# A change to a kernel

A Trainium2 kernel in raw Bass. Each change is traced through the code before it is run; then its result is given, and at the end why.

## The inputs

From the reference program:

~~~python
D_MODEL = 1024
BATCH = 1
SEQ = 256
DEPTH = 1
CHUNK = 64
D_MIX = D_MODEL
N_GROUPS = 4
GROUP_W = D_MIX // N_GROUPS
HEAD_DIM = 64
FOX_HEADS = GROUP_W // HEAD_DIM
FOX_DH = HEAD_DIM
Q_BLOCK = 128
FOX_BIAS_INIT = 2.0
GDN_HEADS = GROUP_W // HEAD_DIM
GDN_DK = HEAD_DIM
GDN_DV = HEAD_DIM
GDN_CONV = 4
HG_HEADS = GROUP_W // HEAD_DIM
HG_DK = HEAD_DIM
HG_DV = HEAD_DIM
HG_KW = HG_HEADS * HG_DK
GLA_HEADS = GROUP_W // HEAD_DIM
GLA_DV = HEAD_DIM
GLA_DK = HEAD_DIM // 2
GLA_KW = GLA_HEADS * GLA_DK
GLA_RANK = 16
GLA_NORM = 16.0
LA_BLOCK = 16
D_FF = ((8 * D_MODEL // 3 + 255) // 256) * 256
FFN_CONV = 3
EPS = 1e-6
IN_SIZES = (
    3 * GROUP_W, FOX_HEADS,
    3 * GROUP_W, GDN_HEADS, GDN_HEADS, GROUP_W,
    HG_KW, HG_KW, GROUP_W, GROUP_W,
    2 * GLA_KW, GROUP_W, GLA_RANK, GROUP_W,
)
IN_COLS = sum(IN_SIZES)
DEPTH_2 = 2
N_A_LAYERS = DEPTH_2 // 2
N_B_LAYERS = DEPTH_2 - N_A_LAYERS
CONV_WIDTH = 3
N_HEADS = 8
HEAD_DIM_2 = D_MODEL // (2 * N_HEADS)
def setup_inputs(seed=0):
    out = dict(first_inputs(seed))
    for name, value in second_inputs(seed + 1).items():
        if name != "x":
            out[name + "_2"] = value
    return out
def setup_inputs(seed=0):
    import zlib
    import numpy as np
    out = dict(_drawn_inputs(seed))
    spreads = {}
    factors = {'fox_b_f': 67.952, 'gla_b_gk': 3.324, 'ffn_conv_b': 2.87, 'g_pre_ple_2': 4.64}
    for name, (base, spread) in spreads.items():
        noise = np.random.default_rng([zlib.crc32(name.encode()), seed]).standard_normal(out[name].shape)
        drawn = base * np.exp(spread * noise) if base else spread * noise
        out[name] = jnp.asarray(drawn.astype(out[name].dtype))
    for name, factor in factors.items():
        out[name] = (out[name] * factor).astype(out[name].dtype)
    return out
~~~

## The kernel

This version passes the check below. Parts that the changes do not touch are left out, as marked.

~~~python
import math
from contextlib import ExitStack
import numpy as np
import concourse.bass as bass
from concourse import mybir
F = mybir.dt.float32
R = mybir.dt.float32r
I32 = mybir.dt.int32
ALU = mybir.AluOpType
ACT = mybir.ActivationFunctionType
AX = mybir.AxisListType.X
P = 128
# ... lines 13 to 15 left out
KC = D // P
# ... lines 17 to 24 left out
HEADS = 4
DH = 64
CHUNK = 64
GROUP = 256
TABLES = "natural_log_exp_and_others"
STEP = {}
N_BLOCKS = 0
for _name, _n in (("mix_in", 15), ("mix_out", 4), ("ffn0", 3 * PAIRS), ("sc_in", 12), ("sc_out", 4),
                  ("ffn1", 3 * PAIRS), ("ple_proj0", 1), ("ple_gate0", 4), ("att", 12), ("att_out", 4), ("ffn2", 3 * PAIRS), ("ple_proj1", 1), ("ple_gate1", 4)):
    STEP[_name] = N_BLOCKS
    N_BLOCKS += _n
W_IN = {"fox_q": 0, "fox_k": 256, "fox_v": 512, "fox_f": 768, "gdn_q": 772, "gdn_k": 1028, "gdn_v": 1284,
        "gdn_b": 1540, "gdn_a": 1544, "gdn_z": 1548, "hg_q": 1804, "hg_f": 2060, "hg_i": 2316,
        "hg_g": 2572, "gla_qk": 2828, "gla_v": 3084, "gla_gk": 3340, "gla_g": 3356}
MIX_ORDER = ("small", "gdn_q", "gdn_k", "gdn_v", "hg_q", "fox_q", "fox_k", "fox_v", "hg_f", "gla_qk",
             "hg_i", "gla_v", "gdn_z", "hg_g", "gla_g")
BLOCK_OF = {n: i for i, n in enumerate(MIX_ORDER)}
CHANNEL_MAJOR = ("gdn_q", "gdn_k", "gdn_v", "hg_q", "gla_qk")
TOKM = {n: i for i, n in enumerate(("fox_q", "fox_k", "fox_v", "hg_f", "hg_i", "gla_v", "gdn_z", "hg_g", "gla_g"))}
SMALL = 28
MASKS = ("e1", "e2", "e4", "e8", "e16", "e32", "e64", "after", "tri", "ones", "tri_again",
         "fox_add", "gdn_add", "eye", "blk_tri", "blk_after", "ind0", "ind1", "same", "packed0", "packed1", "packed2", "packed3",
# ... lines 47 to 52 stand in the diff
                  ("sc_conv", 24), ("gdn_conv", 24), ("ffn_conv0", 3 * 2 * FT), ("ffn_bias", 2 * FT),
                  ("ffn_conv1", 3 * 2 * FT), ("ffn_conv2", 3 * 2 * FT)):
    PC[_name] = N_PC
    N_PC += _n
ROW, N_ROW = {}, 0
for _name, _n in (("fox_b_f", 4), ("gdn_dt", 4), ("gdn_a_log", 4), ("fox_on", 64),
                  ("gdn_on", 64), ("hg_on", 64), ("gla_on", 64), ("b_gk", 128), ("lambda", 256)):
    ROW[_name] = N_ROW
    N_ROW += _n
PREP = ("norm1", "norm2", "pre_mix0", "pre_ffn0", "pre_ple0", "kv", "pre_ffn1", "pre_ple1")
ATT_ORDER = (("k", 0), ("k", 1), ("q", 0), ("q", 1), ("k", 2), ("q", 2), ("v", 0), ("k", 3), ("q", 3),
             ("v", 1), ("v", 2), ("v", 3))
ATT_BANK = (4, 5, 7, 1, 5, 4, 5, 4, 5, 4, 5, 4)
T_PARTS = 5
WIDE = 1 + 2 * (PAIRS - 3)
SC_WIDE = 9
SC_BANKS = ((4, 5, 6), (0, 2, 4), (6, 0, 2), (0, 4, 6))
# ... lines 70 to 76 stand in the diff
    "gdn_by_dve": ("gdn_sums", "gdn_normed"),
    "fox_by_dve": ("fox_sums", "fox_normed"),
    "decay_by_act": ("decay",),
    "grams": ("decay_logs", "qk_gram"),
    "bias_by_act": ("bias_rows", "lambda_exps"),
    "bias_by_pe": ("bias_by_head",),
    "constants": ("eps_set", "ones_set", "zeros"),
}
SUMS_OF_ROW = [3, 3, 4, 4, 3, 4, 4, 4]
LED = (3, 5, 6)
SIX_FIRST = (6, 0, 1, 2, 3, 4, 5, 7)
SQUARES_OF_POST = [5, 5, 3, 5, 5, 5]
SUMS_OF_POST = [2, 1, 0, 2, 1, 2]
N_HEADS = 8
LAMBDA_INIT = 0.8 - 0.6 * math.exp(-0.3)
N_DIST = 384
BIAS_ROWS = 33
def build(nc, weights, small_in, x_in, masks_in, ident_in, channel_in, row_in, w_gk_in, p_in, table_in,
          onehot_in, last_gain_in, out):
# ... lines 96 to 98 left out
    with ExitStack() as ctx:
        sems = {}
        def sem(name):
            if name not in sems:
                sems[name] = ctx.enter_context(nc.semaphore(name))
            return sems[name]
# ... lines 105 to 130 left out
        arena_store = sb("arena", [P, ARENA])
        arena = {"at": 0, "n": 0}
# ... lines 133 to 145 left out
        masks = place([P, len(MASKS), P])
        level_masks = rounded("level_masks", [P, N_LEVEL_MASKS, P], 0)
# ... lines 148 to 157 left out
        gd = place([P, TT, HEADS])
# ... lines 159 to 259 left out
        def mask(name):
            if MASK[name] < N_LEVEL_MASKS:
                return level_masks[:, MASK[name], :].bitcast(F)
            return masks[:, MASK[name], :]
        def packed(lv):
            at = (MASK["packed0"] * P) + (lv + 1) * CHUNK
            return masks.rearrange("p m n -> p (m n)")[:, at:at + CHUNK]
        def block_mask(name):
            at = MASK["blocks0"] * P + ("eye", "pair_t_even", "pair_t_odd").index(name) * HALF
            return masks.rearrange("p m n -> p (m n)")[:, at:at + HALF]
# ... lines 270 to 295 left out
        def rows_of_chunk(c):
            return slice(c * CHUNK, (c + 1) * CHUNK)
# ... lines 298 to 300 left out
        QUARTERS = [slice(HALF * q, HALF * (q + 1)) for q in range(4)]
# ... lines 302 to 311 left out
        def th(v):
            return v.rearrange("p t h -> p (t h)")
# ... lines 314 to 317 left out
        def once(event):
            for group, events in ONCE.items():
                if event in events:
                    return sem(group), events.index(event) + 1
# ... lines 322 to 336 left out
        def _(sp):
            sp.dma_start(channel[:, 0:KC], channel_in[:, 0:KC]).then_inc(sem("gains_loaded"), 16)
            for b in range(4):
                sp.dma_start(x[:, 2 * b:2 * b + 2, :], x_in[:, 2 * b:2 * b + 2, :]).then_inc(sem(f"x_loaded{b}"), 16)
                quarter = slice(b * BLK // 4, (b + 1) * BLK // 4)
                sp.dma_start(raw[:, 1, quarter], weights[0][:, quarter]) \
                    .then_inc(sem(f"x_loaded{b}") if b < 3 else raw_loaded[1], 16)
                if b == 0:
                    sp.dma_start(raw[:, 0, 0:KC * SMALL], small_in).then_inc(raw_loaded[0], 16)
            for half, done in enumerate((sem("half_loaded"), raw_loaded[2])):
                part = slice(half * BLK // 2, (half + 1) * BLK // 2)
                sp.dma_start(raw[:, 2, part], weights[1][:, part]).then_inc(done, 16)
            sp.dma_start(ident[:, :], ident_in).then_inc(sem("ident_and_channel"), 16)
            sp.dma_start(channel[:, KC:N_PC], channel_in[:, KC:N_PC]).then_inc(sem("ident_and_channel"), 16)
            def weights_in(n):
                sp.wait_ge(lo_ready, n - RING + 1)
                sp.dma_start(raw[:, n % RING, :], weights[n - 1]).then_inc(raw_loaded[n % RING], 16)
            def weights_in_pieces(n):
                sp.wait_ge(lo_ready, n - RING + 1)
                for piece in range(3):
                    rows = slice(32 * piece, 32 * piece + 32)
                    sp.dma_start(raw[rows, n % RING, :], weights[n - 1][rows]).then_inc(sem("piece_loaded"), 16)
                    pieces[0] += 1
                    sp.wait_ge(sem("piece_loaded"), 16 * pieces[0])
                sp.dma_start(raw[96:P, n % RING, :], weights[n - 1][96:P]).then_inc(raw_loaded[n % RING], 16)
            pieces = [0]
# ... lines 363 to 370 stand in the diff
                weights_in_pieces(n)
            weights_in(14)
            whole = (N_BLOCKS - RING) // RING
            with sp.Fori(5, 1 + whole) as i:
                for s in range(RING):
                    sp.wait_ge(lo_ready, RING * i + (s - RING + 1))
                    sp.dma_start(raw[:, s, :], weights[bass.ds(RING * i + (s - 1), 1)].rearrange("a p n -> (a p) n")) \
                        .then_inc(raw_loaded[s], 16)
            for n in range(RING + whole * RING, N_BLOCKS):
                weights_in(n)
            for b in range(4):
                t, half = divmod(b, 2)
                sp.wait_ge(x_chunk, 7 * KC + b + 1)
                sp.dma_start(out[t * P:(t + 1) * P, half * 512:(half + 1) * 512], by_quarter[:, b, :]).then_inc(sem("stored"), 16)
            sp.wait_ge(sem("stored"), 16 * 4)
        @block.gpsimd
        def _(pool):
            own, count = sem("pool_own"), [0]
            def link(ins):
# ... lines 390 to 413 left out
        def _(pe):
            def mm(o, lhs, rhs, start=True, stop=True):
                return pe.matmul(o, lhs, rhs, start=start, stop=stop)
# ... lines 417 to 419 left out
            def columns(n0, slot, bank, operand, channel_major=True, middle=(), chunks=None):
                block_ready(n0)
                a_hi, a_lo = operand
                for f in range(2):
# ... lines 424 to 426 left out
                    for k in range(KC):
                        if chunks is not None and f == 0:
                            pe.wait_ge(lo_chunk, chunks + k)
                        if channel_major:
# ... lines 431 to 433 left out
                            mm(o, ws_hi, a_hi[:, k, :], k == 0, False)
                            mm(o, ws_hi, a_lo[:, k, :], False, False)
                            last = mm(o, ws_lo, a_hi[:, k, :], False, k == KC - 1)
                        else:
                            tok = slice(f * P, (f + 1) * P)
                            at = slice(k * 256, (k + 1) * 256)
                            ws_hi, ws_lo = w_hi[:, slot, at], w_lo[:, slot, at]
                            o = PS[:, bank, f * 256:(f + 1) * 256]
                            mm(o, a_hi[:, k, tok], ws_hi, k == 0, False)
                            mm(o, a_hi[:, k, tok], ws_lo, False, False)
                            last = mm(o, a_lo[:, k, tok], ws_hi, False, k == KC - 1)
# ... lines 445 to 512 left out
            def channel_rows(n0, slot, operand, k0, first, final, bank_of=lambda c: c // 2, signal=True, at_chunk=None,
# ... lines 514 to 516 left out
                for c in order:
# ... lines 518 to 520 left out
                    for kk in range(2):
                        at = kk * D + c * P
                        ws_hi, ws_lo = w_hi[:, slot, at:at + P], w_lo[:, slot, at:at + P]
                        add(o, ws_hi, a_hi[:, k0 + kk, :], first and kk == 0 and c % 2 == 0)
                        add(o, ws_hi, a_lo[:, k0 + kk, :])
                        last = add(o, ws_lo, a_hi[:, k0 + kk, :], False, final and kk == 1)
# ... lines 527 to 550 left out
            def mean_of_y(q):
# ... lines 552 to 561 left out
                if q == 0:
                    pe.wait_ge(sem("table_loaded"), 32)
                    mm(PS[0:N_HEADS, 6, 0:N_DIST], table, onehot).then_inc(once("bias_by_head")[0], 1)
# ... lines 565 to 576 left out
            def last_layer(p, q):
                def token_major(slot, operand, k0, b, bank, first, final, high=True, low=True):
                    t, half = divmod(b, 2)
                    tok = slice(t * P, (t + 1) * P)
                    o = PS[:, bank, :]
                    for kk in range(2):
                        at = slice(kk * D + half * 512, kk * D + (half + 1) * 512)
                        hi, lo = (a[:, k0 + kk, tok] for a in operand)
                        if high:
                            add(o, hi, w_hi[:, slot, at], first and kk == 0)
                            last = add(o, lo, w_hi[:, slot, at])
                        if low:
                            last = add(o, hi, w_lo[:, slot, at], False, final and kk == 1)
# ... lines 590 to 629 left out
                    token_major((n + 2) % RING, operand_of(p + 1), 4, b, b, False, False, high=False)
                block_ready(n + 3)
                gate(3, 0).then_inc(bank_summed, 1)
                gate(3, 1).then_inc(bank_summed, 1)
                mean_by_token()
                gate(2, 2)
                pe.wait_ge(sem("x_rstd"), p + 2)
                pe.wait_ge(sem("proj_copied"), 5)
                for b in range(4):
                    turn_x(b)
                gate(3, 2).then_inc(bank_summed, 1)
                gate(2, 3)
                gate(3, 3).then_inc(bank_summed, 1)
            def turn_mixed(banks):
                for t in range(TT):
                    for j in [2 * b + j for b in banks for j in range(2)]:
                        at = (j % 2) * TOK + t * P
                        last = pe.transpose(PS[:, 4 + j // 2, at:at + P], xn[:, t, j * P:(j + 1) * P], ident[:, :])
                        if t == TT - 1 and j % 2:
# ... lines 649 to 662 stand in the diff
                    at = slice(k * SMALL, (k + 1) * SMALL)
                    o = PS[0:SMALL, 7, 0:TOK]
                    add(o, w_hi[:, 0, at], h_hi[:, k, :], k == 0)
                    add(o, w_lo[:, 0, at], h_hi[:, k, :])
                    last = add(o, w_hi[:, 0, at], h_lo[:, k, :], False, k == KC - 1)
                    if k == KC - 1:
                        last.then_inc(block_used, 1)
                for k in range(KC):
                    if k % 2 == 0 and k < 6:
                        pe.wait_ge(sem("quarter_lo"), k // 2 + 1)
                    for lo in range(2):
                        pe.wait_ge(lo_chunk if lo else hi_chunk, k + 1)
                        if k == 6 and lo == 0:
                            block_ready(1)
                        a = h_lo if lo else h_hi
                        for f in range(2):
                            at = slice(k * 256 + f * P, k * 256 + (f + 1) * P)
                            o = PS[:, 5, f * TOK:(f + 1) * TOK]
# ... lines 681 to 691 stand in the diff
                pe.wait_ge(sem("proj_bank_read0"), 1)
                for t in range(TT):
                    last = pe.transpose(PS[:, 1, t * SMALL:(t + 1) * SMALL], small_t[:, t * P:(t + 1) * P],
                                        ident[0:SMALL, 0:SMALL])
                last.then_inc(sem("small_turned"), 1)
            def gk_product():
                for t in range(TT):
                    last = mm(PS[:, 2, t * P:(t + 1) * P], gk_t[:, t * P:(t + 1) * P], w_gk)
                last.then_inc(sem("gk_projected"), 1)
            def exact(name):
                return level_masks[:, MASK[name], :]
            def project(n, f, ks=range(KC)):
                slot, bank = n % RING, bank_of_block(n)
                low_last = n == 2 or 4 <= n <= 7
                if f == 0 and ks[0] == 0:
                    if low_last:
                        pe.wait_ge(hi_ready, n + 1)
                    else:
                        block_ready(n)
                    if n > 4:
                        pe.wait_ge(sem(f"proj_bank_read{n % 2}"), {5: 1, 6: 2}.get(n, n // 2))
                tok = slice(f * P, (f + 1) * P)
                if low_last:
                    last = project_by_part(n, f, slot, bank)
                for k in () if low_last else ks:
# ... lines 717 to 723 left out
                    else:
                        at = slice(k * 256, (k + 1) * 256)
# ... lines 726 to 749 left out
            def gdn_tokens(parts, ready):
                pe.wait_ge(sem("gk_read"), 1)
                pe.wait_ge(sem("gdn_convolved"), ready)
                for s in parts:
                    for t in range(TT):
                        for f in range(2):
                            last = pe.transpose(PS[:, s, t * TOK + f * P:t * TOK + (f + 1) * P],
                                                chm[:, 2 * s + f, t * P:(t + 1) * P], ident[:, :])
                last.then_inc(sem("gdn_token_major"), 1)
            def gdn_channels():
                pe.wait_ge(*once("gdn_normed"))
                for s, v in enumerate((qn, kn, qi)):
                    w = v.rearrange("p (t c) d -> p t (c d)", t=TT)
                    for pair in range(2):
                        for t in range(TT):
                            last = pe.transpose(PS[:, s, pair * TOK + t * P:pair * TOK + (t + 1) * P],
                                                w[:, t, pair * P:(pair + 1) * P], ident[:, :])
                last.then_inc(sem("gdn_channel_major"), 1)
            def unit_of(v, t, h):
                return v[64 * (h % 2):64 * (h % 2) + 64, h // 2, t * P:(t + 1) * P]
# ... lines 770 to 775 stand in the diff
                for part in (ngd_hi, ngd_lo):
                    for hh in range(2):
                        g = part[:, :, hh:hh + 3:2].rearrange("p t (h o) -> p t h o", o=1).to_broadcast([P, TT, 2, CHUNK])
                        add(o[:, hh * 256:(hh + 1) * 256].rearrange("p (t h n) -> p t h n", t=TT, n=CHUNK), exact("blk_tri"), g)
                for c in range(2):
                    for t, h in ALL_UNITS:
                        k = unit_of(kn_t, t, h)[:, rows_of_chunk(c)]
                        mm(gram_bank(0, t, h, c), k, k)
                add(o, mask("same"), gd_tri.rearrange("p u n -> p (u n)"), False, True).then_inc(once("decay_logs")[0], 1)
                for c in range(2):
                    for t, h in ALL_UNITS:
                        last = mm(gram_bank(6, t, h, c), unit_of(kn_t, t, h)[:, rows_of_chunk(c)],
                                  unit_of(qn_t, t, h)[:, rows_of_chunk(c)])
                last.then_inc(once("qk_gram")[0], 1)
            def block_products(bank, lhs, rhs):
                for u in range(8):
                    for r in QUARTERS:
                        last = mm(block_at(bank, u, r), lhs[r, u, :], rhs[r, u, :])
                return last
            def gdn_cx(lv):
                pe.wait_ge(sem("inv_ready"), lv + 1)
                pe.wait_ge(sem("ct_ready"), lv + 1)
                if lv in (1, 3):
                    for u in range(8):
                        for q, r in enumerate(QUARTERS):
                            last = mm(block_at(2, u, r), c_t[r, u, (q % 2) * HALF:(q % 2 + 1) * HALF], inv[r, u, :])
                else:
                    for u in range(8):
                        for c in range(2):
                            r = rows_of_chunk(c)
                            last = mm(block_at(2, u, r), c_t[r, u, :], inv[r, u, :])
                last.then_inc(sem("cx"), 1)
            def gdn_xcx(lv):
# ... lines 809 to 813 left out
                for u in range(8):
                    for even, odd in (QUARTERS[0:2], QUARTERS[2:4]):
                        mm(block_at(0, u, even), y_gd[odd, u, :], inv_t[odd, u, :])
                        last = mm(block_at(0, u, odd), ident[odd, odd], inv_t[odd, u, :])
                last.then_inc(sem("xcx"), 1)
            def gdn_solve():
                pe.wait_ge(sem("inv_t_ready"), 6)
                for t, h in ALL_UNITS:
                    m, u = u_of(t, h), t * HEADS + h
                    for c in range(2):
                        r = rows_of_chunk(c)
                        mm(chunk_bank(2, u, c), inv_full[r, m, :], v_gd[r, u, :])
                for t, h in ALL_UNITS:
# ... lines 827 to 829 left out
                    for c in range(2):
                        r = rows_of_chunk(c)
                        last = mm(PS[a:a + 64, c, at:at + CHUNK], kg[r, u, :], inv_full[r, m, :])
                last.then_inc(sem("solved"), 1)
            def gdn_state_in(c):
                t, half = divmod(c, 2)
                r = slice(64 * half, 64 * half + 64)
                tok = slice(c * CHUNK, (c + 1) * CHUNK)
# ... lines 838 to 840 left out
                for h in range(HEADS):
                    a = slice(64 * (h % 2), 64 * (h % 2) + 64)
                    bank, at = 3 * (h % 2), (h // 2) * DH
                    mm(PS[r, bank, at:at + DH], w_t[a, h // 2, tok], state[a, h // 2, :])
                    at += P * (1 + t)
                    last = mm(PS[r, bank, at:at + DH], qi_t[a, h // 2, tok], state[a, h // 2, :])
                last.then_inc(sem("w_state"), 1)
            def gdn_state_out(c):
                t, half = divmod(c, 2)
                r = slice(64 * half, 64 * half + 64)
                pe.wait_ge(sem("v_new"), c + 1)
                for h in range(HEADS):
                    a = slice(64 * (h % 2), 64 * (h % 2) + 64)
                    u = t * HEADS + h
                    if c < 3:
                        mm(PS[a, 2, (h // 2) * DH:(h // 2 + 1) * DH], ko[r, u, :], v_new[r, u, :])
                    last = mm(PS[r, 1, u * DH:(u + 1) * DH], a_qk[r, u_of(t, h), :], v_new[r, u, :])
# ... lines 858 to 866 left out
            def fox_logits(r):
# ... lines 868 to 871 left out
                tri3 = level_masks[:, MASK["tri"]:MASK["tri"] + 3, :].rearrange("p a n -> p (a n)")
# ... lines 873 to 879 left out
                for hh in range(2):
                    a = slice(64 * hh, 64 * hh + 64)
# ... lines 882 to 894 left out
            def fox_values(r):
                pe.wait_ge(sem("fox_probs_copied"), r + 1)
                for hh in range(2):
# ... lines 898 to 900 left out
                    mm(o[:, 0:DH], probs_t[:, h, 2, :], v(0))
                    mm(o[:, DH:P], probs_t[:, h, 0, :], v(0), True, False)
                    last = mm(o[:, DH:P], probs_t[:, h, 1, :], v(1), False, True)
# ... lines 904 to 911 left out
            def la_exponents(k, part):
# ... lines 913 to 919 left out
                for t in range(TT):
                    first, second = MASK["e1"] + 2 * k, MASK["tri"] if k == 3 and t == 1 else MASK["e1"] + 2 * k + 1
                    rhs = level_masks[:, first:second + 1:second - first, :]
                    for f in range(2) if part == 0 else (2,):
                        o = PS[:, 6 + t, f * TOK:(f + 1) * TOK] if part == 0 else PS[:, 6, t * TOK:(t + 1) * TOK]
                        o = o.rearrange("p (m n) -> p m n", m=2)
                        mm(o, la_hi[:, t, f * P:(f + 1) * P], rhs, True, False)
                        last = mm(o, la_lo[:, t, f, :], rhs, False, True)
                last.then_inc(sem("hg_exps" if part == 0 else "gla_exps"), 1)
            def la_rows(h):
                if h < 4:
                    return slice(64 * (h % 2), 64 * (h % 2) + 64), h // 2
                return slice(32 * (h - 4), 32 * (h - 4) + 32), 2
            def la_pairs(lv):
                def pairs(heads):
                    for t in range(TT if lv < 7 else 1):
                        for j in range(2 if lv < 6 else 1):
                            for h in heads:
# ... lines 938 to 940 left out
                                if lv < 6:
                                    c = (la_bank(h) + j) % 2
                                    tok = slice(t * P + c * CHUNK, t * P + (c + 1) * CHUNK)
                                    last = mm(chunk_pair_bank(t, h, c), k[:, tok], q[:, tok])
                                elif lv == 6:
                                    last = mm(chunk_pair_bank(t, h, 0), k[:, t * P:t * P + CHUNK],
                                              q[:, t * P + CHUNK:(t + 1) * P])
                                else:
                                    last = mm(pair_bank(h), k[:, 0:P], q[:, P:TOK])
# ... lines 950 to 1142 left out
            def logits(h):
# ... lines 1144 to 1146 left out
                for m in range(2):
                    r = slice(64 * m, 64 * m + 64)
                    mm(PS[:, 6 + m, 0:TOK], q_t[r, h, P:TOK], k_t[r, h, :])
                    last = mm(PS[:, 6 + m, TOK:TOK + P], q_t[r, h, 0:P], k_t[r, h, 0:P])
# ... lines 1151 to 1174 left out
            def heads_mean(j):
# ... lines 1176 to 1178 left out
                mm(PS[:, mean_bank[j], :], ones_r[:, :], head_sq[:, j % 2, 0, :], True, False)
                pe.wait_ge(sem("head_squares_lo"), j + 1)
                mm(PS[:, mean_bank[j], :], ones_r[:, :], head_sq[:, j % 2, 1, :], False, True).then_inc(sem("head_ms"), 1)
# ... lines 1182 to 1225 left out
        def _(act):
# ... lines 1227 to 1233 left out
            def split(n, slot, lap, steady=True):
# ... lines 1235 to 1237 left out
                act.activation(w_hi[:, slot, :], raw[:, slot, :], ACT.Copy).then_inc(hi_ready, 1)
# ... lines 1239 to 1277 left out
            def first_chunks():
                for b in range(4):
# ... lines 1280 to 1282 left out
                    quarter = slice(b * BLK // 4, (b + 1) * BLK // 4)
                    act.activation(w_hi[:, 1, quarter], raw[:, 1, quarter], ACT.Copy) \
# ... lines 1285 to 1287 left out
                    if b == 1:
                        act.wait_ge(raw_loaded[0], 16)
                        act.activation(w_hi[:, 0, 0:KC * SMALL], raw[:, 0, 0:KC * SMALL], ACT.Copy).then_inc(hi_ready, 1)
                    act.activation(sq4[:, b, :], flat(x[:, 2 * b:2 * b + 2, :]), ACT.Square).then_inc(sem("x_squares"), 1)
                act.wait_ge(sem("half_loaded"), 16)
                act.activation(w_hi[:, 2, 0:BLK // 2], raw[:, 2, 0:BLK // 2], ACT.Copy).then_inc(sem("quarter_hi"), 1)
                act.wait_ge(raw_loaded[2], 16)
                act.activation(w_hi[:, 2, BLK // 2:BLK], raw[:, 2, BLK // 2:BLK], ACT.Copy).then_inc(hi_ready, 1)
# ... lines 1296 to 1327 left out
            def mixed_hi(banks):
                for b in banks:
                    act.wait_ge(sem("mixed_turned"), b + 1)
                    act.activation(flat(act_hi[:, 2 * b:2 * b + 2, :]), PS[:, 4 + b, :], ACT.Copy).then_inc(sem("mixed_hi"), 1)
# ... lines 1332 to 1336 left out
            rstd_x(0, 6, (r_1, r_1_col))
            def block_hi(n):
                split(n, n % RING, n // RING + 1)
            def tokens_from(n):
                act.wait_ge(block_used, n + 1)
                for t in range(TT):
                    ins = act.activation(tokm[:, t, TOKM[MIX_ORDER[n]], :], PS[:, 4 + n % 2, t * GROUP:(t + 1) * GROUP],
                                         ACT.Copy, scale=r_1_col[:, 2 * t:2 * t + 1])
                ins.then_inc(sem(f"proj_bank_read{n % 2}"), 1)
            def gdn_last_tap(s, n):
                if s == 0:
                    act.wait_ge(sem("ident_and_channel"), 48)
                act.wait_ge(sem("gdn_scaled"), s + 1)
                for f in range(2):
                    ins = act.activation(chm[:, 2 * s + f, :], PS[:, bank_of_block(n), f * TOK:(f + 1) * TOK], ACT.Identity,
                                         scale=ch("gdn_conv", 3 * 6 + 2 * s + f))
                ins.then_inc(sem("gdn_last_tap"), 1)
            def gates():
                act.wait_ge(sem("mix_inputs"), 32)
# ... lines 1356 to 1369 stand in the diff
                act.activation(th(e_rest), PS[:, 0, 8:16], ACT.Exp)
                for hh in range(2):
                    a = slice(64 * hh, 64 * hh + 64)
                    ins = act.activation(e_last[a].rearrange("p t c r -> p (t c) r"),
                                         PS[a, 0, 16:32].rearrange("p (u h) -> p u h", h=HEADS)[:, :, hh:hh + 3:2], ACT.Exp)
                ins.then_inc(once("gate_exps")[0], 1)
            def gk_logs():
                act.wait_ge(sem("gk_logits"), 1)
                log_sigmoid(la[:, :, 2, :], 1)
            def log_sigmoid(dst, k):
                s = sq[:, (k - 1) * 512:(k - 1) * 512 + dst.shape[1] * dst.shape[2]].rearrange("p (t n) -> p t n", t=TT)
                link(act.activation(s, dst, ACT.Abs))
                link(act.activation(s, s, ACT.Exp, scale=-1.0))
                act.activation(s, s, ACT.Ln, bias=1.0).then_inc(sem("logits_ln"), 1)
            def gdn_silu_qk():
                act.wait_ge(sem("gdn_taps"), 2)
                v = flat(chm[:, 0:4, :])
                act.activation(v, v, ACT.Silu).then_inc(sem("gdn_convolved"), 1)
            def silu_v_and_queries():
# ... lines 1389 to 1404 left out
            def gdn_channels():
                act.wait_ge(sem("gdn_channel_major"), 1)
                act.activation(chm[:, 0:6, :].rearrange("p f n -> p (f n)"),
                               PS[:, 0:3, :].rearrange("p b n -> p (b n)"), ACT.Copy).then_inc(once("gdn_copied")[0], 1)
# ... lines 1409 to 1411 left out
            def chunk_copy(dst, bank, c):
                r = rows_of_chunk(c)
                return act.activation(flat(dst[r]), PS[r, bank + c, :], ACT.Copy)
            def gdn_cx(lv):
                act.wait_ge(sem("cx"), lv + 1)
                act.activation(flat(y_gd), PS[:, 2, 0:8 * HALF], ACT.Copy).then_inc(sem("cx_copied"), 1)
            def gdn_solve():
                act.wait_ge(sem("solved"), 1)
                for c in range(2):
                    chunk_copy(u_gd, 2, c)
                    ins = act.activation(w_t.rearrange("p h (t c n) -> p h t c n", t=TT, c=2)[:, :, :, c, :],
                                         PS[:, c, 0:256].rearrange("p (h t n) -> p h t n", h=2, t=TT), ACT.Copy)
# ... lines 1424 to 1449 left out
            def fox_turn():
                act.wait_ge(sem("fox_turned"), 1)
                act.activation(flat(fq_t), PS[:, 6, :], ACT.Copy, scale=ch("fox_qn"))
                act.activation(flat(fk_t), PS[:, 7, :], ACT.Copy, scale=ch("fox_kn")).then_inc(once("fox_copied")[0], 1)
            def la_parts():
                act.wait_ge(sem("la_ready"), 1)
                act.activation(la_hi, la.rearrange("p t f n -> p t (f n)"), ACT.Copy).then_inc(sem("la_hi"), 1)
# ... lines 1457 to 1464 left out
            def fox_copy(r):
                act.wait_ge(sem("fox_probs_turned"), r + 1)
                act.activation(probs_t[:, 2 * r:2 * r + 2, :, :].rearrange("p h j n -> p h (j n)"), PS[:, 6:8, 0:3 * P],
                               ACT.Copy).then_inc(sem("fox_probs_copied"), 1)
# ... lines 1469 to 1472 left out
            def la_turn_keys():
                act.wait_ge(sem("hg_keys_turned"), 1)
                act.activation(flat(chm[:, 9:11, :]), PS[:, 2, :], ACT.Copy).then_inc(sem("la_keys"), 1)
            def la_exps(k, part):
                tfn = lambda v: v.rearrange("p (f t n) -> p t f n", t=TT, n=P)
                slot = 2 * (k % 2)
                if part == 0:
                    if k >= 2:
                        act.wait_ge(sem("level_operand"), 2 * k - 2)
                    act.wait_ge(sem("hg_exps"), k + 1)
                    for j in range(2):
                        src = PS[:, 6:8, :].rearrange("p t (f l n) -> p t f l n", l=2, n=P)[:, :, :, j, :]
                        ins = act.activation(tfn(w_lv[:, slot + j, 0:512]), src, ACT.Exp)
                    ins.then_inc(sem("hg_exp"), 1)
                else:
                    act.wait_ge(sem("gla_exps"), k + 1)
                    src = PS[:, 6, :].rearrange("p (t l n) -> p l t n", l=2, n=P)
                    act.activation(w_lv[:, slot:slot + 2, 512:768].rearrange("p l (t n) -> p l t n", n=P), src, ACT.Exp) \
                        .then_inc(sem("level_exp"), 1)
            def la_diagonals():
                act.wait_ge(sem("pairs_read"), 7)
                act.activation(a_la[0:CHUNK, :, 0:CHUNK], a_packed[0:CHUNK, :, :], ACT.Copy)
                act.activation(a_la[CHUNK:P, :, CHUNK:P], a_packed[CHUNK:P, :, :], ACT.Copy) \
                    .then_inc(sem("diagonals_spread"), 1)
# ... lines 1497 to 1504 stand in the diff
            gdn_silu_qk()
            gdn_last_tap(2, 3)
            block_hi(6)
            gdn_squares()
            silu_v_and_queries()
            rstd16("gdn_sums", "gdn_rstd", 1.0)
            tokens_from(BLOCK_OF["fox_q"])
            block_hi(7)
            tokens_from(BLOCK_OF["fox_k"])
            gdn_channels()
            block_hi(8)
            fox_squares()
            gdn_grams()
            tokens_from(BLOCK_OF["fox_v"])
            block_hi(9)
            for lv in range(5):
                gdn_cx(lv)
                if lv == 0:
                    block_hi(10)
                if lv == 1:
                    rstd16("fox_sums", "fox_rstd", 1.0 / DH)
                    tokens_from(BLOCK_OF["hg_f"])
                    block_hi(11)
# ... lines 1528 to 1530 left out
                if lv == 3:
                    block_hi(12)
# ... lines 1533 to 1539 left out
            block_hi(13)
            block_hi(14)
# ... lines 1542 to 1550 left out
            block_hi(15)
# ... lines 1552 to 1560 left out
            block_hi(16)
# ... lines 1562 to 1564 left out
            block_hi(17)
            heads_squares(1)
            heads_rstd(1)
            block_hi(18)
            mixed_hi((2, 3))
            block_hi(19)
            block_hi(20)
            prepare(1)
            def ffn(f, p):
# ... lines 1574 to 1584 left out
                def low_part(bank, n_used, copied):
# ... lines 1586 to 1588 left out
                    act.activation(low, PS[:, bank:bank + 2, TOK:512], ACT.Copy).then_inc(sem("low_copied"), 1)
# ... lines 1590 to 1599 left out
                def hid_part(q, odd):
                    act.wait_ge(sem("hidden_ready"), q + (PAIRS * f + 1))
                    act.activation(hid[odd][0], hidden, ACT.Copy).then_inc(sem("hidden_hi"), 1)
# ... lines 1603 to 1626 left out
                if f:
                    act.wait_ge(sem("p_loaded"), 16 * f)
                    act.activation(p_hi, p_tok, ACT.Copy).then_inc(sem("p_hi"), 1)
# ... lines 1630 to 1640 left out
            def low_part(bank, n_used, copied):
                act.wait_ge(block_used, n_used)
                act.wait_ge(sem("parts_added"), copied - 1)
                act.activation(low, PS[:, bank:bank + 2, TOK:512], ACT.Copy).then_inc(sem("low_copied"), 1)
            for i in range(4):
# ... lines 1646 to 1667 left out
                act.activation(act_hi[:, 2 * i:2 * i + 2, :], hidden, ACT.Copy).then_inc(sem("sc_hi"), 1)
# ... lines 1669 to 1674 left out
            act.activation(bias_row, PS[0:N_HEADS, 6, 0:N_DIST], ACT.Copy).then_inc(once("bias_rows")[0], 1)
            prepare_led(3)
            def ffn_and_ple(layer, p, q):
# ... lines 1678 to 1691 left out
                act.activation(proj_67, PS[:, 7, :], ACT.Copy).then_inc(sem("proj_copied"), 1)
# ... lines 1693 to 1712 left out
            def proj_copy(b):
                act.activation(by_quarter[:, b, :], PS[:, 4 + b, :], ACT.Copy).then_inc(sem("proj_copied"), 1)
# ... lines 1715 to 1759 left out
            def copy_weights(h):
# ... lines 1761 to 1764 left out
                act.activation(flat(at_wt[:, h % 4, :, :]), PS[:, bank, 0:384], ACT.Copy).then_inc(sem("att_copied"), 1)
            def values(j):
                idx = ATT_ORDER.index(("v", j))
                act.wait_ge(block_used, a0 + idx + 1)
                for t in range(TT):
                    ins = act.activation(v_tok[:, t, 256 * j:256 * j + 256], PS[:, ATT_BANK[idx], t * 256:(t + 1) * 256], ACT.Copy,
# ... lines 1771 to 1843 left out
        def _(dve):
# ... lines 1845 to 1891 left out
            for b in range(4):
                quarter = slice(b * BLK // 4, (b + 1) * BLK // 4)
# ... lines 1894 to 1920 left out
            def gates_in():
                dve.wait_ge(*once("small_ready"))
                dve.wait_ge(sem("mix_inputs"), 32)
                tt(gate_z, small[:, :, 16:24], row[:, 0:8].rearrange("p (o n) -> p o n", o=1).to_broadcast([P, TT, 8]),
                   ALU.add).then_inc(once("gates_z")[0], 1)
            def gates():
                dve.wait_ge(*once("gates_exp"))
                mark(stt(lf, gate_z[:, :, 0:4], 0.0, gate_l[:, :, 0:4], ALU.min, ALU.subtract))
                mark(stt(gd, gate_z[:, :, 4:8], 0.0, gate_l[:, :, 4:8], ALU.max, ALU.add))
# ... lines 1930 to 1933 left out
                mark(tt(ngd, gd, ea.rearrange("p (o n) -> p o n", o=1).to_broadcast([P, TT, 4]), ALU.mult))
                settle()
                ts(gd, ngd, -1.0, None, ALU.mult).then_inc(once("gates_ready")[0], 1)
# ... lines 1937 to 1955 left out
            def gate_products():
                dve.wait_ge(*once("gate_exps"))
# ... lines 1958 to 1966 left out
                for d in range(1, 4):
                    for f in range(2):
                        dst = chm[:, 2 * s + f, d:TOK]
                        mark(stt(dst, PS[:, bank_of_block(n), f * TOK:(f + 1) * TOK - d], ch("gdn_conv", (3 - d) * 6 + 2 * s + f),
                                 dst, ALU.mult, ALU.add))
                    settle()
                signal(sem(f"proj_bank_read{n % 2}"), 1)
                dve.sem_inc(sem("gdn_taps"), 1)
            def hg_queries():
                n = BLOCK_OF["hg_q"]
                dve.wait_ge(block_used, n + 1)
                tt(chm[:, 6:8, :], pair(bank_of_block(n)), units(r_1, 2), ALU.mult).then_inc(sem(f"proj_bank_read{n % 2}"), 1)
            def gla_queries_and_keys():
                n = BLOCK_OF["gla_qk"]
                dve.wait_ge(block_used, n + 1)
                stt(chm[:, 8, :], PS[:, 4 + n % 2, 0:TOK], 32.0 ** -0.5, r_1, ALU.mult, ALU.mult)
                tt(chm[:, 11, :], PS[:, 4 + n % 2, TOK:512], r_1, ALU.mult).then_inc(sem(f"proj_bank_read{n % 2}"), 1)
            def gdn_sums():
                dve.wait_ge(*once("gdn_squares"))
# ... lines 1986 to 1991 stand in the diff
                mark(tt(qn, psu(0), unit(stat[:, 8:16], DH), ALU.mult))
                mark(tt(kn, psu(1), unit(stat[:, 16:24], DH), ALU.mult))
                dve.wait_ge(sem("gdn_token_major"), 2)
                mark(dve.tensor_copy(v_gd, psu(2)))
                settle()
                mark(tt(qi, qn, unit(th(e_g), DH), ALU.mult))
                signal(once("gdn_normed")[0], 1)
                mark(tt(kg, kn, unit(th(e_g), DH), ALU.mult))
                mark(tt(ko, kn, unit(th(be_rest), DH), ALU.mult))
                tri = mask("gdn_add")[:, CHUNK:P].rearrange("p (a b n) -> p a b n", a=1, b=1).to_broadcast([P, TT, 2, CHUNK])
                for hh in range(2):
                    g = gd[:, :, hh:hh + 3:2].rearrange("p t (h o) -> p t h o", o=1).to_broadcast([P, TT, 2, CHUNK])
                    mark(tt(gd_tri[:, 4 * hh:4 * hh + 4, :].rearrange("p (t h) n -> p t h n", t=TT), tri, g, ALU.mult))
                settle()
            def gdn_grams():
                dve.wait_ge(*once("decay"))
                for t, h in ALL_UNITS:
                    u = u_of(t, h)
                    mark(stt(mt_gd[:, u, :], PS[:, u // 4, (u % 4) * CHUNK:(u % 4 + 1) * CHUNK], beta[:, t, h:h + 1], dec_t[:, u, :],
# ... lines 2011 to 2047 left out
            def gdn_state_in(c):
                t, half = divmod(c, 2)
                r = slice(64 * half, 64 * half + 64)
# ... lines 2051 to 2053 left out
                for hh in range(2):
                    us = slice(t * 4 + hh, t * 4 + hh + 3, 2)
# ... lines 2056 to 2159 left out
            def la_all():
# ... lines 2161 to 2189 left out
                for lv in range(8):
# ... lines 2191 to 2201 left out
                    if lv == 5:
                        operand(7)
                    if lv == 6:
                        gate_gains(0, 2)
                        gdn_gate()
                        block_lo(16)
            def block_lo(n):
                split(n, n % RING)
            def half_lo(n, half):
                dve.wait_ge(hi_ready, n + 1)
                part = slice(half * BLK // 2, (half + 1) * BLK // 2)
                ins = tt(w_lo[:, n % RING, part], raw[:, n % RING, part], w_hi[:, n % RING, part].bitcast(F), ALU.subtract)
                if half:
                    ins.then_inc(lo_ready, 1)
            gdn_scale(0, 1)
            block_lo(3)
            gates_in()
            gdn_taps(0, 1)
            gk_logits()
# ... lines 2221 to 2232 stand in the diff
            block_lo(6)
            gdn_norms()
            block_lo(7)
            block_lo(8)
            gdn_grams()
            gdn_first_inverse()
            gdn_a_qk()
            block_lo(9)
            for lv in range(5):
                if lv < 4:
                    gdn_next_block(lv)
                if lv == 4:
                    gla_queries_and_keys()
                    block_lo(11)
                if lv in (1, 2):
                    half_lo(10, lv - 1)
                if lv == 3:
                    fox_scale()
                gdn_xcx(lv)
# ... lines 2252 to 2270 left out
            block_lo(13)
# ... lines 2272 to 2274 left out
            block_lo(14)
# ... lines 2276 to 2278 left out
            block_lo(17)
            heads_sums(1)
            la_norm()
            block_lo(18)
            mixed_lo((2, 3))
            block_lo(19)
# ... lines 2285 to 2821 left out
def mask_table():
# ... lines 2823 to 2825 left out
    one = {"tri": r <= c, "ones": r >= 0 * c, "after": r > c, "blk_tri": same & (r <= c), "blk_after": same & (r > c),
           "ind0": (r < CHUNK) & (c >= 0), "ind1": (r >= CHUNK) & (c >= 0), "same": same}
# ... lines 2828 to 2850 left out
    rows = [one[n] + np.zeros((P, P)) for n in MASKS]
# ... lines 2852 to 2859 left out
def kernel(**inputs):
# ... lines 2861 to 2867 left out
    arrays = {
        "weights": weight_stream(a), "small_in": small_columns_of(a), "x_in": by_channel(a["x"][0]), "masks_in": mask_table(),
# ... lines 2870 to 2880 left out
~~~

## The check

Each version is built for the chip and then run in the instruction-level simulator with its race detector on. The run must end, and the outputs must be finite and agree with the reference within bounds. A version can fail by a data race, a semaphore race, a deadlock, NaN or inf, wrong values, a read of memory that it has not written, or a refusal by the build. The simulator fills memory that was never written with NaN and refuses most reads of bytes that still belong to an earlier tile. The race detector takes semaphore waits and drains, with what follows from them, as order. Queue order serves between TensorE's matmuls and transposes, except in the row-tile case below; on another engine it does not order a compute instruction's write after an earlier compute instruction's read, whatever the distance. It also counts as data races, when nothing orders them, two engines on one PSUM bank and 32-partition quadrant, reads included; two matmuls from different row tiles of one tiling mode into one bank and quadrant; and two Pool instructions in which different Q7 cores both read or both write the same 16 partitions, the cores being counted from each operand's start partition. A wait on an engine's compute instruction covers its earlier compute instructions. Most reads of SBUF or PSUM bytes last written under another tensor's name are refused, padding included.

## Change 1, to the kernel above

~~~diff
--- before.py
+++ after.py
@@ -47,6 +47,7 @@
          "blocks0", "blocks1")
 MASK = {n: i for i, n in enumerate(MASKS)}
 N_LEVEL_MASKS = MASK["blk_tri"] + 1
+GATE_MASKS = slice(MASK["blk_tri"], MASK["ind1"] + 1)
 PC, N_PC = {}, 0
 for _name, _n in (("norm1", 8), ("norm2", 8), ("pre_mix0", 8), ("pre_ffn0", 8), ("pre_ple0", 8),
                   ("pre_mix1", 8), ("kv", 8), ("pre_ffn1", 8), ("pre_ple1", 8), ("subln", 1), ("fox_qn", 1), ("fox_kn", 1), ("post", 48),
@@ -70,7 +71,7 @@
 def low_base(f):
     return WIDE * f + SC_WIDE * (f > 0)
 ONCE = {
-    "gates_by_act": ("small_ready", "masks_rounded", "gates_exp", "gate_exps"),
+    "gates_by_act": ("small_ready", "gates_exp", "masks_rounded", "gate_exps"),
     "gates_by_dve": ("gates_z", "gates_ready"),
     "gdn_by_act": ("gdn_squares", "gdn_rstd", "gdn_copied"),
     "fox_by_act": ("fox_squares", "fox_rstd", "fox_copied"),
@@ -363,8 +364,10 @@
             sp.dma_start(w_gk, w_gk_in).then_inc(sem("ident_and_channel"), 16)
             weights_in(3)
             sp.dma_start(row[:, :], row_in.partition_broadcast(P)).then_inc(sem("mix_inputs"), 16)
-            sp.dma_start(masks, masks_in).then_inc(sem("mix_inputs"), 16)
+            sp.dma_start(masks[:, GATE_MASKS, :], masks_in[:, GATE_MASKS, :]).then_inc(sem("mix_inputs"), 16)
             weights_in(4)
+            for others in (slice(0, GATE_MASKS.start), slice(GATE_MASKS.stop, len(MASKS))):
+                sp.dma_start(masks[:, others, :], masks_in[:, others, :]).then_inc(sem("masks_loaded"), 16)
             for n in range(5, 12):
                 weights_in(n)
             for n in (12, 13):
@@ -649,14 +652,15 @@
                             last.then_inc(sem("mixed_turned"), 1)
             def gates():
                 pe.wait_ge(*once("gates_ready"))
-                pe.wait_ge(*once("masks_rounded"))
+                pe.wait_ge(sem("mix_inputs"), 32)
                 o = PS[:, 0, :]
-                mm(o[:, 0:8], mask("blk_tri"), th(gd))
+                mm(o[:, 0:8], masks[:, MASK["blk_tri"], :], th(gd))
                 mm(o[:, 8:16], mask("blk_after"), th(gd))
                 for c in range(2):
                     last = mm(o[:, 16:32].rearrange("p (t c h) -> p c t h", t=TT, c=2)[:, c], mask(f"ind{c}"), gd)
                 last.then_inc(sem("gate_sums"), 1)
             def first_columns():
+                SMALL_BEHIND = ((), (), (0,), (1,), (2, 3), (4, 5), (6,), (7,))
                 def small_products(k):
                     if k == 0:
                         block_ready(0)
@@ -681,11 +685,8 @@
                             last = add(o, w_hi[:, 1, at], a[:, k, :], k == 0 and f == 0 and lo == 0, k == KC - 1 and lo == 1)
                             if lo == 0:
                                 add(o, w_lo[:, 1, at], a[:, k, :])
-                    if k >= 2 and k < KC - 1:
-                        small_products(k - 2)
-                small_products(KC - 3)
-                small_products(KC - 2)
-                small_products(KC - 1)
+                    for kk in SMALL_BEHIND[k]:
+                        small_products(kk)
                 last.then_inc(block_used, 1)
             def turn_small():
                 pe.wait_ge(sem("ident_and_channel"), 48)
@@ -770,6 +771,7 @@
             qn_t, kn_t, qi_t = chm[:, 0:2, :], chm[:, 2:4, :], chm[:, 4:6, :]
             bank2 = lambda b: PS[:, b:b + 2, :].rearrange("p b n -> p (b n)").rearrange("p (u n) -> p u n", n=P)
             def gdn_grams():
+                pe.wait_ge(*once("masks_rounded"))
                 pe.wait_ge(*once("gdn_copied"))
                 o = PS[:, 2, :]
                 add(o.rearrange("p (u n) -> p u n", n=CHUNK), exact("eye"), units(exact("gdn_add")[:, 0:CHUNK], 8), start=True)
@@ -1356,14 +1358,16 @@
                 act.wait_ge(sem("small_turned"), 1)
                 act.activation(small.rearrange("p t n -> p (t n)"), PS[:, 1, 0:TT * SMALL], ACT.Copy) \
                     .then_inc(once("small_ready")[0], 1)
-                act.activation(level_masks[:, :, :], masks[:, 0:N_LEVEL_MASKS, :], ACT.Copy) \
-                    .then_inc(once("masks_rounded")[0], 1)
                 act.wait_ge(*once("gates_z"))
                 link(act.activation(gate_l, gate_z, ACT.Abs))
                 link(act.activation(gate_l, gate_l, ACT.Exp, scale=-1.0))
                 act.activation(gate_l, gate_l, ACT.Ln, bias=1.0)
                 act.activation(ea, rows("gdn_a_log", 4), ACT.Exp)
                 act.activation(beta, small[:, :, 24:28], ACT.Exp, scale=-1.0).then_inc(once("gates_exp")[0], 1)
+            def round_masks():
+                act.wait_ge(sem("masks_loaded"), 32)
+                act.activation(level_masks[:, :, :], masks[:, 0:N_LEVEL_MASKS, :], ACT.Copy) \
+                    .then_inc(once("masks_rounded")[0], 1)
             def gate_exps():
                 act.wait_ge(sem("gate_sums"), 1)
                 act.activation(th(e_g), PS[:, 0, 0:8], ACT.Exp)
@@ -1497,8 +1501,9 @@
             block_hi(3)
             gdn_last_tap(0, 1)
             gates()
+            block_hi(4)
             gk_logs()
-            block_hi(4)
+            round_masks()
             gdn_last_tap(1, 2)
             block_hi(5)
             gate_exps()
@@ -1986,6 +1991,7 @@
                 dve.tensor_reduce(stat[:, 8:24], sq.rearrange("p (u d) -> p u d", d=DH), AX, ALU.add) \
                     .then_inc(once("gdn_sums")[0], 1)
             def gdn_norms():
+                dve.wait_ge(*once("masks_rounded"))
                 dve.wait_ge(*once("gdn_rstd"))
                 link(ts(stat[:, 8:16], stat[:, 8:16], DH ** -0.5, None, ALU.mult))
                 psu = lambda b: PS[:, b, :].rearrange("p (u d) -> p u d", d=DH)
@@ -2221,12 +2227,12 @@
             gates()
             gate_parts()
             gk_logs()
+            block_lo(4)
             gdn_scale(1, 2)
-            block_lo(4)
             gdn_taps(1, 2)
             gate_products()
+            block_lo(5)
             gdn_scale(2, 3)
-            block_lo(5)
             gdn_taps(2, 3)
             hg_queries()
             gdn_sums()
~~~

### Trace

1. The hunks, in order.
 - `GATE_MASKS` is added as a slice.
 - `ONCE["gates_by_act"]` swaps `masks_rounded` and `gates_exp`.
 - SP loads the gate masks under `mix_inputs`, and the rest after `weights_in(4)` under `masks_loaded`.
 - PE `gates` waits on `mix_inputs` 32 and reads `masks` for `blk_tri`.
 - `first_columns` changes where the small products of bank 7 come among the products of bank 5.
 - PE `gdn_grams` gains a wait on `masks_rounded`.
 - ACT's rounding moves into `round_masks`, and `block_hi(4)` moves before `gk_logs`.
 - DVE `gdn_norms` gains a wait on `masks_rounded`.
 - DVE `block_lo(4)` and `block_lo(5)` each move ahead of a `gdn_scale`.

2. Mask indices. Counting `MASKS`: e1 to e64 are 0 to 6, after 7, tri 8, ones 9, tri_again 10, fox_add 11, gdn_add 12, eye 13, blk_tri 14, blk_after 15, ind0 16, ind1 17, same 18. `N_LEVEL_MASKS` is 15 and `GATE_MASKS` is 14:18. The other two slices are 0:14 and 18:len. The three pieces cover every row once, with no overlap.
 Are all the masks read in PE `gates` in the first piece? `blk_tri` is read directly from `masks`. `blk_after`, `ind0` and `ind1` have indices of at least 15, so `mask()` also returns `masks`. All four lie in 14:18. The operand is fp32 beside fp32 `gd`, as the former `.bitcast(F)` view was, and its values are 0 and 1. Legal and equal.

3. DMA semaphores. `mix_inputs` gets 16 from `row` and 16 from the gate masks. The printed waits on it ask for 32, the full sum. `masks_loaded` gets 16 twice, and ACT waits for 32. The Trainium skill's DMA page warns that an intermediate count on a shared semaphore proves nothing; each wait here is for the total of everything issued, so both transfers have landed.

4. Count of `gates_by_act`. New targets: small_ready 1, gates_exp 2, masks_rounded 3, gate_exps 4. ACT issues `gates()` (1, then 2), `block_hi(4)`, `gk_logs()`, `round_masks()` (3), `gdn_last_tap(1, 2)`, `block_hi(5)`, `gate_exps()` (4). Emission order matches the tuple. Does the DVE wait for `gates_exp` at 2 still mean `beta` is written? The second increment is on the `beta` activation, and ACT's queue is strict FIFO, so yes.

5. The removed wait on PE. Previously `gates` waited on `masks_rounded`, which also covered ACT's read of bank 1 for `small`. Now `gates_ready` comes from DVE after `dve.wait_ge(*once("gates_exp"))`, which is 2 and covers `small_ready`. The products write bank 0, and the dropped activation read no PSUM. Who still guards PE's reads of `level_masks`? The first printed reader after `gates` is `gdn_grams`, with `exact("eye")`, `exact("gdn_add")` and `exact("blk_tri")`; it now waits for 3. `gdn_tokens`, `gdn_channels`, `turn_small` and `gk_product` read `ident` or `w_gk` instead. `fox_logits` and `la_exponents` read later masks; the PE call list is left out, though they depend on fox and la data produced later.

6. Reads of the late part of `masks`. PE `mask("same")`, index 18, is in the second late DMA. Its wait on `masks_rounded` follows ACT's `masks_loaded` 32, so that read is ordered behind the transfer transitively. DVE reads `mask("gdn_add")`, index 12, from `level_masks` in `gdn_norms`, after its new wait for 3; `gate_products` had already waited for 4. `packed` and `block_mask` uses belong to the inverse and later, behind the same DVE wait. Pool's body (390 to 413) is left out, so nothing can be established there. `gates_in` reads `row`, covered by 32, and no mask.

7. `first_columns`. Old order: k=2 does 0, k=3 does 1, k=4 does 2, k=5 does 3, k=6 does 4, then 5, 6, 7. New: k=2 does 0, k=3 does 1, k=4 does 2 and 3, k=5 does 4 and 5, k=6 does 6, k=7 does 7. Each of 0 to 7 runs once in rising order, so start falls on 0 and stop on 7.
 Is operand 5 ready at k=5? The loop has already waited `lo_chunk` and `hi_chunk` to 6, so `h_hi[:, 5]` and `h_lo[:, 5]` are written; at k=4, product 3 is ready since both counts are 5. `block_ready(0)` is still inside product 0. Bank 5 and bank 7 are separate groups, so neither's first flag clears the other's bits.
 `last` inside `small_products` is local. The outer `last` remains the k=7 low product, whose `block_used` increment still comes before that on small product 7. The sum is 2 as before.

8. SP for a cycle. The loop `Fori(5, ...)` continues at block 15 after `weights_in(14)`, so RING is 3. `weights_in(3)` waits for `lo_ready` 1, and `weights_in(4)` for 2. The late mask DMAs need only 2, met by blocks 0 and 1, whose parts PE already needed in `first_columns`. `weights_in(5)` waits for 3. `round_masks` therefore waits on a DMA that needs nothing ACT does after it.

9. ACT and DVE reordering. ACT's `block_hi(4)` uses slot 1. Raw block 4 arrives after `lo_ready` 2, and the old tenant, block 1, is finished by `first_columns`. The inner waits of `split` are left out. ACT's `gk_logs` waits on DVE's `gk_logits`, issued before DVE's `gates()`. DVE's `gk_logs` gets its logarithm after `block_hi(4)`, which needs no DVE work past it. DVE `block_lo(4)` waits for `hi_ready` 5, from `block_hi(4)`, ahead of `gdn_last_tap(1, 2)`; so ACT's wait for `gdn_scaled` 2 is then served by `gdn_scale(1, 2)`. DVE `block_lo(5)` follows `gate_products`, whose `gate_exps` comes after `block_hi(5)`, so its input is done. `gdn_last_tap(2, 3)` on ACT needs `gdn_scaled` 3, which comes next on DVE and needs nothing later from ACT. No cycle is visible.

10. Same-engine hazards from the moves. With `block_lo(4)` no longer between `gdn_scale` and `gdn_taps`, is a DVE pair now unordered? ACT's `gdn_last_tap` waits for `gdn_scaled`, and the taps update `chm` that this ACT instruction wrote. The start of `gdn_taps` is left out; the order existed through ACT rather than through distance. `block_lo` touches `w_lo`, `raw` and `w_hi` only, none of the gate buffers. On ACT, `block_hi(4)` does not touch the gate or `sq` buffers.

11. Weighing. The riskiest new access is PE's read of `same` and `level_masks` in `gdn_grams`, after the one full mask load became two stages; `pe.wait_ge(*once("masks_rounded"))`, with ACT's wait for 32 behind it, closes it. The remaining risk is an unseen early reader of a late mask, or an unseen alias of `level_masks`. The forecast is that the version passes.

Verdict before the run: it passes the check (chance of passing: 84 in 100).

### Result

The version failed with a data race.

~~~text
RaceCondition: Single-core race (core 0)
WRITE(level_masks_49) without proper synchronization with prior op READ(arena) which is PE instruction #189, but this WRITE is only synchronized with PE instructions through #116.
Prior Instruction I-404 :  PE Matmult wait:S[mix_inputs]>=32 out=[dt.float32@PS_set:[[4096, 128], [1, 8]]] in=[dt.float32@arena_set+11752:[[24344, 128], [1, 8]], dt.float32@arena_set+1792:[[24344, 128], [1, 128]]] start_tensor_calc=True stop_tensor_calc=True tile_size=(128, 128) tile_position=(0, 0) 
Current Instruction I-6490 : ACT Activation wait:S[masks_loaded]>=32 out=[dt.float32r@level_masks_49_set:[[1920, 128], [1, 1920]]] in=[dt.float32@arena_set:[[24344, 128], [1, 1920]], 0, 1, 0] func=ActivationFunctionType.Copy  update:S[gates_by_act]++1
~~~

## Trying a fix

PE #189 is the `blk_tri` product in `gates`: it waits for `mix_inputs` 32 and reads `arena` at 1792 = 14 * 128, mask 14. The ACT write is `round_masks`, which reads `arena` from 0 and writes 15 * 128 = 1920 elements of `level_masks_49`. The race between the two names shows that `level_masks` lies over the first 15 masks, so rounding is in place. The change dropped PE's wait on `masks_rounded` and made it read `masks`, while ACT waits only for the DMA and is ordered behind PE through #116. The rounding must follow that read, and `gate_sums` counts it. Waiting at the present call could block on left-out PE work that needs `block_hi(5)`; just before `gate_exps`, that wait already stood. Masks 15 to 17 lie outside the write.

~~~diff
--- before.py
+++ after.py
@@ -1366,4 +1366,5 @@
                 act.activation(beta, small[:, :, 24:28], ACT.Exp, scale=-1.0).then_inc(once("gates_exp")[0], 1)
             def round_masks():
+                act.wait_ge(sem("gate_sums"), 1)
                 act.wait_ge(sem("masks_loaded"), 32)
                 act.activation(level_masks[:, :, :], masks[:, 0:N_LEVEL_MASKS, :], ACT.Copy) \
@@ -1504,7 +1505,7 @@
             block_hi(4)
             gk_logs()
-            round_masks()
             gdn_last_tap(1, 2)
             block_hi(5)
+            round_masks()
             gate_exps()
             gdn_silu_qk()
~~~

`gate_sums` is raised by the last product of `gates`, so ACT's write now follows PE's read of mask 14. ACT already waited for that count at `gate_exps`, and the late mask loads need only `lo_ready` 2, so no new cycle is visible. `masks_rounded` stays 3 and `gate_exps` 4. The remaining risk is a left-out early reader of `level_masks`, or another race that this one hid. Chance of passing: 85 in 100.

The patched version passed the check.

The pass bears out that ACT's in-place rounding lacked an order against PE's read in `gates`; the patched version was not run on a chip. This cures the fault. It gives up the overlap of rounding with those products and puts the rounding behind `block_hi(5)`. Calling `round_masks()` right after `gate_exps()`, with the last two names of `gates_by_act` swapped, may be another place; it was not run, and left-out readers of the masks could still matter there. That left-out PE work needs `block_hi(5)` is a guess.

## Why change 1 failed

A write into bytes that another engine reads needs an order against that read, before it or behind it, and a wait for the DMA that filled the bytes gives none. Before the change, PE's wait on `masks_rounded` put the rounding first and the read second. The change dropped that order and set none in its place: ACT's next wait on those PE products stood only in `gate_exps()`, after the write.

On a chip (not run) the missing order is real, but `blk_tri` comes from a boolean expression, so the bytes are 0.0 or 1.0, and their Copy should leave them unchanged. The product would likely be right.

The trace in hindsight. Step 2 stopped short. Its index coverage and values hold, but it closed the direct read `masks[:, MASK["blk_tri"], :]` with "Legal and equal" without asking whether `masks` and `level_masks` share storage. Step 5 then asked, beside the PSUM banks, only who guards PE's reads of `level_masks`. It never asked what keeps ACT's later write away from PE's read of `masks`, although it noted that the old wait was gone.

The printed declarations pointed to it: `masks` is the first `place` call printed after the arena starts at 0 (lines between are left out), and `rounded("level_masks", [P, N_LEVEL_MASKS, P], 0)` carries that offset. `mask()` also returns the rounded name for every index below `N_LEVEL_MASKS`, which the new line bypasses.

Step 11 filed "an unseen alias of `level_masks`" as a leftover risk when the alias was already suggested in print, and ranked the wrong access as riskiest. The deciding counts of steps 2 and 4 hold, and the patched version kept the order of `gates_by_act` that step 4 checked.

To carry over. When a conversion is moved later and a reader is switched to the unconverted name, check whether the two names share bytes; if they do, find the wait that holds the in-place write behind that reader.
